# A change to a kernel

A Trainium2 kernel in raw Bass. Each change is traced through the code before it is run; then its result is given, and at the end why.

## The inputs

From the reference program:

~~~python
D_MODEL = 1024
BATCH = 1
SEQ = 2048
DEPTH = 1
CHUNK = 64
ROPE_THETA = 10000.0
EPS = 1e-6
NEG_INF = -1e30
ATT_HEAD_DIM = 64
ATT_WIDTH = D_MODEL // 2
ATT_HEADS = ATT_WIDTH // ATT_HEAD_DIM
ATT_KV_HEADS = ATT_HEADS // 4
ATT_GROUP = ATT_HEADS // ATT_KV_HEADS
KV_WIDTH = ATT_KV_HEADS * ATT_HEAD_DIM
WINDOW = 128
WINDOW_CHUNKS = WINDOW // CHUNK
WIN_KEYS = WINDOW_CHUNKS * CHUNK
HGRN_WIDTH = D_MODEL - ATT_WIDTH
HGRN_EXPAND = 128
HGRN_HEADS = HGRN_WIDTH // HGRN_EXPAND
HGRN_HEAD_K = HGRN_EXPAND
HGRN_HEAD_V = HGRN_WIDTH // HGRN_HEADS
D_MIX = ATT_WIDTH + HGRN_WIDTH
_IN_SIZES = (ATT_WIDTH, KV_WIDTH, KV_WIDTH, ATT_WIDTH,
             HGRN_WIDTH, HGRN_WIDTH, HGRN_WIDTH, HGRN_WIDTH)
P_IN = int(sum(_IN_SIZES))
SPLIT_POINTS = tuple(int(v) for v in np.cumsum(_IN_SIZES)[:-1])
kernel_name = "hybrid_swa_sink_hgrn2_block"
_drawn_inputs = setup_inputs
def setup_inputs(seed: int = 0) -> dict:
    key = jax.random.key(seed)
    ks = jax.random.split(key, 8)
    x = jax.random.normal(ks[0], (BATCH, SEQ, D_MODEL), jnp.float32)
    w_norm_pre = 1.0 + 0.01 * jax.random.normal(ks[1], (DEPTH, D_MODEL), jnp.float32)
    w_in = jax.random.normal(ks[2], (DEPTH, D_MODEL, P_IN), jnp.float32) * D_MODEL ** -0.5
    attn_sinks = 0.5 * jax.random.normal(ks[3], (DEPTH, ATT_HEADS), jnp.float32)
    hgrn_lb = 0.1 * jax.random.normal(ks[4], (DEPTH + 1, HGRN_WIDTH), jnp.float32)
    hgrn_norm = 1.0 + 0.01 * jax.random.normal(ks[5], (DEPTH, HGRN_HEAD_V), jnp.float32)
    w_out = jax.random.normal(ks[6], (DEPTH, D_MIX, D_MODEL), jnp.float32) * D_MIX ** -0.5
    w_norm_post = 1.0 + 0.01 * jax.random.normal(ks[7], (DEPTH, D_MODEL), jnp.float32)
    return {"x": x, "w_norm_pre": w_norm_pre, "w_in": w_in, "attn_sinks": attn_sinks,
            "hgrn_lb": hgrn_lb, "hgrn_norm": hgrn_norm, "w_out": w_out,
            "w_norm_post": w_norm_post}
def setup_inputs(seed=0):
    import zlib
    import numpy as np
    out = dict(_drawn_inputs(seed))
    spreads = {}
    factors = {'w_norm_pre': 3.397, 'attn_sinks': 64.0, 'hgrn_norm': 37.797, 'w_norm_post': 46.243}
    for name, (base, spread) in spreads.items():
        noise = np.random.default_rng([zlib.crc32(name.encode()), seed]).standard_normal(out[name].shape)
        drawn = base * np.exp(spread * noise) if base else spread * noise
        out[name] = __import__('jax').numpy.asarray(drawn.astype(out[name].dtype))
    for name, factor in factors.items():
        out[name] = (out[name] * factor).astype(out[name].dtype)
    return out
~~~

## The kernel

This version passes the check below. Parts that the changes do not touch are left out, as marked.

~~~python
import math
from contextlib import ExitStack
import numpy as np
import concourse.bass as bass
from concourse import mybir
FP32 = mybir.dt.float32
FP32R = mybir.dt.float32r
INT32 = mybir.dt.int32
ALU = mybir.AluOpType
ACT = mybir.ActivationFunctionType
AX = mybir.AxisListType
P = 128
SEQ, D_MODEL = 2048, 1024
N = 512
TILES = SEQ // N
KT = D_MODEL // P
CHUNK = 64
CHUNKS = N // CHUNK
PAIRS = N // P
HEADS = 4
QT = 4
EPS = 1e-6
NEG_INF = -1e30
SCALE = 0.125
ROPE_THETA = 10000.0
K_TILE, V_TILE = 0, 1
Q0, Z0 = 2, 2 + QT
H0 = Z0 + QT
OUT0 = H0 + 4 * HEADS
WT = OUT0 + KT
ROPE_TILES = [K_TILE] + [Q0 + j for j in range(QT)]
RAW_SLOTS = 4
SPLIT_SLOT = [s for r in (4, 4, 4, 4, 4, 4, 4, 3, 3) for s in range(r)]
FAST = 2
T_TILES = 8
B11, B21, B12, B22 = OUT0, OUT0 + 2, OUT0 + 4, OUT0 + 6
T1, T3, T2, T4 = WT, WT + 2, WT + 4, WT + 6
P1A, P1B, P7A, P7B, P2A, P6A, P4A, P2B, P6B, P4B, P5A, P5B, P3A, P3B = range(OUT0, OUT0 + 14)
FAST_ROWS = [B11, B11 + 1, T3, T3 + 1, B21, T2, T4, B21 + 1, T2 + 1, T4 + 1, T1, T1 + 1, B22, B22 + 1]
FAST_WT = OUT0 + len(FAST_ROWS)
SPLIT_SLOT = SPLIT_SLOT * FAST + [w % 4 for w in range(FAST_WT)] * (TILES - FAST)
assert WT == 34 and OUT0 == 26 and FAST_WT % 4 == 0 and FAST == 2
UNITS = [(w, k, i) for w, ks in ((P1A, (0, 1)), (P1B, (2, 3)), (P7A, (0, 1)), (P7B, (2, 3)), (P2A, (0, 1)), (P6A, (0, 1)), (P4A, (0, 1)))
         for k in ks for i in range(2)]
UNITS += [(w, k, i) for w in (P2B, P6B, P4B) for k in (2, 3) for i in range(2)]
UNITS += [(P5A, k, i) for k in (0, 1) for i in range(2)] + [(P5B, k, i) for i in range(2) for k in (2, 3)]
UNITS += [(w, k, i) for i in range(2) for w, ks in ((P3A, (0, 1)), (P3B, (2, 3))) for k in ks]
S1, S2, S4 = range(3)
def index(t, w):
    return t * WT + w if t < FAST else FAST * WT + (t - FAST) * FAST_WT + w
def where(i):
    t, w = divmod(i, WT)
    return (t, w) if t < FAST else (FAST + (i - FAST * WT) // FAST_WT, (i - FAST * WT) % FAST_WT)
def tiles_of(t):
    return WT if t < FAST else FAST_WT
def rows_of(t, w):
    return FAST_ROWS[w - OUT0] if t >= FAST and w >= OUT0 else w
SCORES0 = Z0 + 2
PAIR0 = H0 + 3
XSQ = [s for s in range(PAIR0 + 3, OUT0) if (s - 1 - H0) % 4 != 0][:KT]
MIXA = {SCORES0 + CHUNKS + 4: (0, 1), SCORES0 + CHUNKS + 5: (2, 3)}
H_PARTS = {OUT0 + 1: (0, 1, 2), OUT0 + 2: (3, 4, 5), OUT0 + 3: (6, 7)}
XSUM = 2
V_TURN = SCORES0
V_PLACE = tuple(range(V_TILE + 1, V_TILE + 5))
STORES = ((2, (0, 1), 2), (3, (0,), 3), (3, (1,), 4), (0, (0, 1), 6), (1, (0, 1), 8))
LAST_STORES = STORES[:-1] + ((1, (0,), 7), (1, (1,), 8))
PLAIN_STORES = ((0, (0, 1), 1, 1), (1, (0, 1), 3, 0), (2, (0, 1), 4, 2), (3, (0,), 5, 0), (3, (1,), 6, 0))
SUMS_IN = (FAST - 1, H0 + 8), (FAST, 5)
SUMS_OUT = ((FAST - 1, WT - 2, 0), (FAST, 0, 2)), ((FAST, H0, 0), (FAST, H0 + 2, 2))
SUMS_AT = 5
RES_AT = ((WT - 3, WT - 1),) * FAST + ((None, None),) * (TILES - FAST - 1) + ((H0, H0 + 1),)
def forget(h):
    return H0 + 4 * h
def query(h):
    return H0 + 4 * h + 1
def value(h):
    return H0 + 4 * h + 2
def gate(h):
    return H0 + 4 * h + 3
def out_step(h):
    return gate(h) + (4 if h < HEADS - 1 else 2)
def before(i):
    return next((j for j in range(i - 1, -1, -1) if SPLIT_SLOT[j] == SPLIT_SLOT[i]), None)
def split_at(s):
    return [w for w in (s + 2, s + 3) if w - s == (2 if w % WT in (0, 1, 2, 31, 32, 33) else 3)]
def splits(t, s):
    return [t * WT + w for w in split_at(s) if 3 < t * WT + w < FRESH]
LATE = 6
FRESH = WT + LATE
DVE_LOW = range(4, FRESH)
FIRST_SPLIT = 2
ENTRY = [(w, k - lag, part) for first, last in ((0, 2), (2, 4), (4, 6), (6, 8)) for w in (K_TILE, V_TILE)
         for k in range(first, last + 1) for lag, part in ((0, 0), (1, 1), (1, 2)) if first <= k - lag < last]
Y_POOL = (0, 2)
P_STEP = SCORES0 + 2 * PAIRS - 1
DVE_TURN = 1
FILL = {1: 1, 2: 1}
class Count:
    def __init__(self, sem, per_tile, early=None):
        early = per_tile if early is None else early
        self.sem, self.sizes, self.per_tile = sem, [early] * FAST + [per_tile] * (TILES - FAST), max(early, per_tile)
    def start(self, engine):
        engine.sem_inc(self.sem, self.per_tile)
    def after(self, tile, i):
        assert -self.per_tile <= i < self.sizes[tile]
        return self.per_tile + (sum(self.sizes[:tile]) if tile >= 0 else tile * self.per_tile) + i + 1
def hybrid_block(nc, x, x_rows, weights, cos, sin, vectors, w_post, squares, out, kept):
    ctx = ExitStack()
    with ctx:
        def sb(name, shape, dt=FP32):
            return ctx.enter_context(nc.sbuf_tensor(name, [P] + shape, dt))
        def sem(name):
            return ctx.enter_context(nc.semaphore(name))
        raw_at = (nc.sbuf_base + 31) // 32 * 32
        sb("raw_area", [6, KT, P])
        w_raw = nc.alloc_sbuf_tensor_at("w_raw", [P, RAW_SLOTS, KT, P], FP32, offset=raw_at)
        s_hi, s_lo = (nc.alloc_sbuf_tensor_at(n, [P, 3, QT, 2 * P], FP32R, offset=raw_at + i * 12 * QT * 2 * P)
                      for i, n in enumerate(("s_hi", "s_lo")))
        x_in = sb("x_in", [KT, N])
        h_hi, h_lo = sb("h_hi", [KT, N], FP32R), sb("h_lo", [KT, N], FP32R)
        mix_hi, mix_lo = sb("mix_hi", [KT, N], FP32R), sb("mix_lo", [KT, N], FP32R)
        w_hi, w_lo = (sb(n, [max(SPLIT_SLOT) + 1, KT, P], FP32R) for n in ("w_hi", "w_lo"))
        q_gate = sb("q_gate", [2 * QT, N])
        queries = q_gate[:, 0:QT, :].rearrange("p q n -> p (q n)").rearrange(
            "p (h c j n) -> p h c j n", h=2, c=CHUNKS, j=2)
        p_flip = q_gate[:, 0:2, :].rearrange("p q (b n) -> p (q b) n", n=P)
        k_t = sb("k_t", [2, PAIRS + 1, CHUNK])
        k_slots = k_t[:, :, :, :].rearrange("p s i n -> p (s i) n")
        v_t = sb("v_t", [N])
        cos_t, sin_t = sb("cos_t", [N]), sb("sin_t", [N])
        f_a, f_b, f_c, f_d = (sb(f"f_{c}", [N]) for c in "abcd")
        g_a, g_b = sb("g_a", [N]), sb("g_b", [N])
        q_even, k_mid = sb("q_even", [N]), sb("k_mid", [N])
        q_mid = (q_even, v_t)
        v_r, z_r, h_mix = sb("v_r", [N]), sb("z_r", [N]), sb("h_mix", [N])
        probs_at = (nc.sbuf_base + 31) // 32 * 32
        probs = sb("probs", [8, P])
        probs_t = sb("probs_t", [8, P])
        t_probs = nc.alloc_sbuf_tensor_at("t_probs", [P, 2, 2, N], FP32R, offset=probs_at)
        t_more = nc.alloc_sbuf_tensor_at("t_more", [P, 2, 2, N], FP32R, offset=raw_at + 4 * RAW_SLOTS * KT * P)
        v_win = sb("v_win", [CHUNKS, P])
        kv_tok = sb("kv_tok", [2, N])
        v_spare = probs[:, PAIRS:, :].rearrange("p q n -> p (q n)")
        a_t = sb("a_t", [N])
        carry = sb("carry", [HEADS, P])
        read_state = sb("read_state", [PAIRS, P])
        x_sq, x_acc, x_scale = sb("x_sq", [N]), sb("x_acc", [N]), sb("x_scale", [N])
        reset = sb("reset", [N])
        ones_r = sb("ones_r", [P], FP32R)
        ones = ones_r[:, :].bitcast(FP32)
        sq_in = sb("sq_in", [2, P])
        ident = sq_in[:, 0, :]
        causal = sq_in[:, 1, :].bitcast(INT32)
        w_post_t = sb("w_post_t", [2, N])
        vec = sb("vec", [KT + 1 + 2 * HEADS + 8])
        w_pre, w_head = vec[:, 0:KT], vec[:, KT:KT + 1]
        lb_in, sink_in = vec[:, KT + 1:KT + 1 + 2 * HEADS], vec[:, KT + 1 + 2 * HEADS:]
        bounds = sb("bounds", [5 * HEADS])
        lb, lb_rest = bounds[:, 0:HEADS], bounds[:, HEADS:2 * HEADS]
        lb_e, lb_m = bounds[:, 2 * HEADS:4 * HEADS], bounds[:, 4 * HEADS:]
        sink8 = sb("sink8", [8])
        g_mid = sb("g_mid", [PAIRS])
        to_mid, to_end = sb("to_mid", [2, PAIRS]), sb("to_end", [2, PAIRS])
        to_next = sb("to_next", [PAIRS - 1])
        s_stats = sb("s_stats", [5, 8])
        top, s_max, s_sum, s_inv, sink_d = (s_stats[:, i, :] for i in range(5))
        o_sq, o_scale = v_r, v_r
        o_sq_hi, o_sq_lo = mix_hi[:, KT - 1, :], mix_lo[:, KT - 1, :]
        pair_state = probs[:, 0:PAIRS, :]
        a11, a21 = q_gate[:, QT:, 0:2 * P], q_gate[:, QT:, 2 * P:]
        s3 = q_gate[:, 0:2, :].rearrange("p q (k n) -> p (q k) n", k=2)
        s_tmp = q_gate[:, 2:4, :].rearrange("p q (k n) -> p (q k) n", k=2)[:, 0:3, :]
        p1 = [probs_t[:, 4 * i:4 * i + 4, :].rearrange("p b n -> p (b n)") for i in range(2)]
        u2 = [f_a[:, :], f_b[:, :]]
        u4 = [probs[:, 4 * i:4 * i + 4, :].rearrange("p b n -> p (b n)") for i in range(2)]
        t_hi = [t_more[:, 0, :, :], t_probs[:, 1, :, :], t_more[:, 1, :, :], t_probs[:, 0, :, :]], \
               [mix[:, 2 * i:2 * i + 2, :] for mix in (mix_hi, mix_lo) for i in range(2)]
        y_stats = sb("y_stats", [16])
        y_sq, y_bias, y_scale = y_stats[:, 0:8], y_stats[:, 8:12], y_stats[:, 12:16]
        eps = sb("eps", [1])
        bank = [ctx.enter_context(nc.psum_tensor(f"bank{i}", [P, N], FP32)) for i in range(4)]
        head_b = bank[3]
        score_b, turn_b = (ctx.enter_context(nc.psum_tensor(n, [P, 2, N], FP32)) for n in ("score_b", "turn_b"))
        sum_b, att_o, value_b, out_b = turn_b[:, 0, :], turn_b[:, 0, :], turn_b[:, 1, :], turn_b[:, 1, :]
        def acc(w):
            return bank[w % 4 if w <= query(0) else w % 3]
        y_bank = (score_b[:, 0, :], bank[2], bank[0], bank[1]), (turn_b[:, 0, :], score_b[:, 1, :], turn_b[:, 1, :], head_b)
        x_bank, w_bank = (score_b[:, 0, :], turn_b[:, 0, :]), (bank[2], bank[1])
        y_pair, v_bank = (bank[0], head_b), (turn_b[:, 1, :], score_b[:, 1, :])
        x_quarter = [sem(f"x_quarter{k}") for k in range(0, KT, 2)]
        tables_loaded, x_head = sem("tables_loaded"), sem("x_head")
        w_loaded = [sem(f"w_loaded{i}") for i in range(RAW_SLOTS)]
        w_half = [sem(f"w_half{i}") for i in range(2)]
        hi_half, lo_half = ([sem(f"{n}_half{i}") for i in range(2)] for n in ("hi", "lo"))
        w_saved = [sem(f"w_saved{i}") for i in range(max(SPLIT_SLOT) + 1)]
        w_ready = [sem(f"w_ready{i}") for i in range(max(SPLIT_SLOT) + 1)]
        res_loaded = sem("res_loaded")
        stored = [sem(f"stored{i}") for i in range(2)]
        def count(name, per_tile):
            return Count(sem(name), per_tile)
        tile_done = Count(sem("tile_done"), FAST_WT, WT - 2)
        half_done = Count(sem("half_done"), 3, 0)
        x_summed, y_done, values_turned = count("x_summed", 1), count("y_done", 8), count("values_turned", 1)
        scored, turned, weighed = (count(n, PAIRS) for n in ("scored", "turned", "weighed"))
        kv_turned, a_done, u_done = (count(n, HEADS) for n in ("kv_turned", "a_done", "u_done"))
        o_done, o_summed = count("o_done", HEADS), count("o_summed", HEADS)
        hi_split, swapped = count("hi_split", WT), count("swapped", len(ROPE_TILES))
        gate_ln, gate_sig = (count(n, QT + HEADS) for n in ("gate_ln", "gate_sig"))
        f_ln, f_sig, f_log, f_exp = (count(n, HEADS) for n in ("f_ln", "f_sig", "f_log", "f_exp"))
        p_exp, p_turned, v_win_ready = count("p_exp", PAIRS), count("p_turned", PAIRS), count("v_win_ready", 1)
        kv_ready, o_squared, o_rstd = (count(n, HEADS) for n in ("kv_ready", "o_squared", "o_rstd"))
        mixa_hi, mixh_hi = count("mixa_hi", QT), count("mixh_hi", HEADS)
        x_squared, h_hi_done = count("x_squared", KT), count("h_hi_done", KT)
        y_squared, x_rstd, y_rstd = count("y_squared", 8), count("x_rstd", 1), count("y_rstd", 4)
        act_step = count("act_step", 2 * (QT + HEADS) + 2 * HEADS + HEADS + 1 + 4)
        tile_read = count("tile_read", OUT0)
        roped = count("roped", len(ROPE_TILES))
        gate_arg = count("gate_arg", QT + HEADS)
        f_gate, f_scan = count("f_gate", HEADS), count("f_scan", HEADS)
        a_masked, state_done, carried, o_gated, head_mixed = (count(n, HEADS) for n in ("a_masked", "state_done", "carried", "o_gated", "head_mixed"))
        m_sub, gated = (count(n, PAIRS) for n in ("m_sub", "gated"))
        h_lo_done = count("h_lo_done", KT)
        gate_done = count("gate_done", QT + HEADS)
# ... lines 225 to 231 left out
        t_raw, t_sum, t_high, t_low, t_saved = (sem(n) for n in ("t_raw", "t_sum", "t_high", "t_low", "t_saved"))
        lo_split = count("lo_split", WT)
        k_mid_done, o_low = count("k_mid_done", HEADS), count("o_low", HEADS)
        p_normed = count("p_normed", PAIRS)
# ... lines 236 to 241 left out
        pool_setup = sem("pool_setup")
        def gate_log(t, i):
            return score_b[:, 0, :] if t >= FAST and i == QT + 2 else g_a[:, :]
        def forget_log(t, h):
            return turn_b[:, 0, :] if t >= FAST and h >= 2 else f_a[:, :]
        def forget_gate(t, h):
            return turn_b[:, 0, :] if t >= FAST and h >= 2 else f_b[:, :]
        def loaded(sems, uses, tile, i, n=1):
            return (sems, tile * (16 * n * uses) + 16 * n * (i + 1))
        def wait_raw(engine, i):
            engine.wait_ge(w_loaded[i % RAW_SLOTS], 16 * (i // RAW_SLOTS + 1))
        def uses(slot, start, end):
            return SPLIT_SLOT[start:end].count(slot)
        def wait_saved(engine, i):
            slot = SPLIT_SLOT[i]
            engine.wait_ge(w_saved[slot], 32 * uses(slot, LATE, min(i, FRESH)))
        def wait_slot(engine, i):
            if before(i) is None:
                return
            tile, v = where(before(i))
            if tile >= FAST:
                engine.wait_ge(tile_done.sem, tile_done.after(tile, v))
            elif v in (OUT0 + 3, WT - 1):
                engine.wait_ge(y_done.sem, y_done.after(tile, 3 if v == OUT0 + 3 else 7))
            else:
                engine.wait_ge(tile_done.sem, tile_done.after(tile, v - (v > OUT0 + 3)))
        def wait_split(engine, tile, w):
            slot, i = SPLIT_SLOT[index(tile, w)], index(tile, w)
            if i < FRESH:
                engine.wait_ge(lo_split.sem, lo_split.after(tile, w))
            else:
                engine.wait_ge(w_ready[slot], 32 * uses(slot, FRESH, i + 1))
        def v_tok(t, h):
            return v_spare if t >= DVE_TURN and h % 2 else kv_tok[:, 1, :]
        def blocks_done(t, h):
            return (t - DVE_TURN) * HEADS + h + 1
        def square(ap, i, j):
            return by_pair(ap)[32 * i:32 * i + 32, :, 32 * j:32 * j + 32]
        def state_pairs(t):
            return PAIRS if t + 1 < TILES else PAIRS - 1
        def chunk(c, n=1):
            return slice(c * CHUNK, (c + n) * CHUNK)
        def by_pair(ap):
            return ap.rearrange("p (q n) -> p q n", q=PAIRS)
        def pair(p):
            return slice(p * P, (p + 1) * P)
        block = ctx.enter_context(nc.Block())
        @block.sync
        def _(sp):
            def load_x(tile, k):
                if k == 0:
                    sp.wait_ge(h_lo_done.sem, h_lo_done.after(tile - 1, -1))
                    sp.wait_ge(x_squared.sem, x_squared.after(tile - 1, -1))
                    sp.wait_ge(finished.sem, finished.after(tile - 2, -1))
                    sp.wait_ge(finished_pool.sem, finished_pool.after(tile - 2, -1))
                sp.dma_start(x_in[:, k:k + 2, :],
                             x[bass.ts(tile, P), k * N:(k + 2) * N].rearrange("p (k n) -> p k n", n=N)).then_inc(x_quarter[k // 2], 16)
            def load_raw(i):
                if i >= RAW_SLOTS:
                    sp.wait_ge(lo_split.sem, lo_split.after(0, 0) + i - RAW_SLOTS)
                w, slot = i % WT, i % RAW_SLOTS
                sp.dma_start(w_raw[:, slot, :, :],
                             weights[w * P:(w + 1) * P, :].rearrange("p (k m) -> p k m", k=KT)).then_inc(w_loaded[slot], 16)
            def save_split(i):
                w, slot = i % WT, SPLIT_SLOT[i]
                sp.wait_ge(lo_split.sem, lo_split.after(0, 0) + i)
                for part, rows in ((w_hi, kept[0]), (w_lo, kept[1])):
                    sp.dma_start(rows[w * P:(w + 1) * P, :].rearrange("p (k m) -> p k m", k=KT),
                                 part[:, slot, :, :].bitcast(FP32)).then_inc(w_saved[slot], 16)
            def load_split(tile, w):
                slot, row = SPLIT_SLOT[index(tile, w)], rows_of(tile, w)
                wait_slot(sp, index(tile, w))
                wait_saved(sp, index(tile, w))
                if w == P7A and tile == FAST:
                    sp.wait_ge(t_saved, 16 * 2 * T_TILES)
                for part, rows in ((w_hi, kept[0]), (w_lo, kept[1])):
                    sp.dma_start(part[:, slot, :, :].bitcast(FP32),
                                 rows[row * P:(row + 1) * P, :].rearrange("p (k m) -> p k m", k=KT)).then_inc(w_ready[slot], 16)
            def load_sums(j):
                if j == 0:
                    sp.wait_ge(lo_split.sem, lo_split.after(0, 0) + FRESH - 1)
                else:
                    sp.wait_ge(t_saved, 16 * T_TILES)
                for r, w in enumerate((B11, B21, B12, B22)):
                    sp.dma_start(w_raw[:, r, :, :], weights[(w + j) * P:(w + j + 1) * P, :].rearrange("p (k m) -> p k m", k=KT)).then_inc(t_raw, 16)
            def save_sums(j, first):
                sp.wait_ge(t_high, 4 * j + first + 2)
                sp.wait_ge(t_low, 4 * j + first + 2)
                for r, w in ((0, T1), (2, T3)) if first == 0 else ((3, T2), (1, T4)):
                    rows = slice((w + j) * P, (w + j + 1) * P)
                    sp.dma_start(kept[0][rows, :].rearrange("p (k m) -> p k m", k=2), t_hi[j][r].bitcast(FP32)).then_inc(t_saved, 16)
                    sp.dma_start(kept[1][rows, :].rearrange("p (k m) -> p k m", k=KT), w_raw[:, r, :, :]).then_inc(t_saved, 16)
            def store_y(t, stores):
                for b, cols, pieces in stores:
                    sp.wait_ge(finished.sem, finished.after(t, pieces - 1))
                    sp.dma_start(out[bass.ds(t * N + b * P, P), cols[0] * N:(cols[-1] + 1) * N].rearrange("p (h n) -> p h n", n=N),
                                 q_gate[:, 2 * b + cols[0]:2 * b + cols[-1] + 1, :]).then_inc(stored[b // 2], 16)
            def load_tables(t):
                sp.wait_ge(roped.sem, roped.after(t - 1, -1))
                sp.dma_start(cos_t[:, :], cos[bass.ts(t, P), :]).then_inc(tables_loaded, 16)
                sp.dma_start(sin_t[:, :], sin[bass.ts(t, P), :]).then_inc(tables_loaded, 16)
            def load_residual(t, half):
                k = half * KT // 2
                if t + 1 < TILES:
                    sp.wait_ge(h_lo_done.sem, h_lo_done.after(t + 1, k + KT // 2 - 1))
                else:
                    sp.wait_ge(h_lo_done.sem, h_lo_done.after(t, -1))
                    sp.wait_ge(x_squared.sem, x_squared.after(t, -1))
                    sp.wait_ge(finished.sem, finished.after(t - 1, -1))
                    sp.wait_ge(finished_pool.sem, finished_pool.after(t - 1, -1))
                sp.dma_start(x_in[:, k:k + KT // 2, :].rearrange("p (b h) n -> p b (h n)", h=2),
                             x_rows[bass.ds(t * N + half * 2 * P, 2 * P), :].rearrange("(b p) f -> p b f", p=P)).then_inc(res_loaded, 16)
            def load_half(w, half):
                k = slice(half * KT // 2, (half + 1) * KT // 2)
                sp.dma_start(w_raw[:, w, k, :], weights[w * P:(w + 1) * P, half * KT // 2 * P:(half + 1) * KT // 2 * P].rearrange(
                    "p (k m) -> p k m", m=P)).then_inc(w_half[w] if half == 0 else w_loaded[w], 16)
            def load_first_x(k):
                sp.dma_start(x_in[:, k:k + 2, :], x[0:P, k * N:(k + 2) * N].rearrange("p (k n) -> p k n", n=N)).then_inc(x_quarter[k // 2], 16)
            sp.dma_start(x_in[:, 0, :], x[0:P, 0:N]).then_inc(x_head, 16)
            sp.dma_start(vec[:, :], vectors).then_inc(vec_loaded, 16)
            load_half(K_TILE, 0)
            sp.dma_start(x_in[:, 1, :], x[0:P, N:2 * N]).then_inc(x_quarter[0], 16)
            load_half(V_TILE, 0)
            load_first_x(2)
            load_half(K_TILE, 1)
            load_first_x(4)
            load_half(V_TILE, 1)
            load_first_x(6)
            for t in range(TILES):
                for w in range(tiles_of(t)):
                    i = index(t, w)
                    if FIRST_SPLIT <= i < FRESH:
                        load_raw(i)
                    if LATE + RAW_SLOTS <= i <= FRESH:
                        save_split(i - RAW_SLOTS)
                    if i == FRESH + 1:
                        for late in range(FRESH + 1 - RAW_SLOTS, FRESH):
                            save_split(late)
                    if i >= FRESH:
                        load_split(t, w)
                    if t == 0 and w == RAW_SLOTS:
                        load_tables(0)
                    if w - H0 in range(0, KT, 2) and t + 1 < TILES:
                        load_x(t + 1, w - H0)
                    if w == OUT0 and t + 1 < TILES:
                        load_tables(t + 1)
                    if (t, w) in SUMS_IN:
                        load_sums(SUMS_IN.index((t, w)))
                    for j in range(2):
                        for first in (0, 2):
                            if (t, w, first) in SUMS_OUT[j]:
                                save_sums(j, first)
                    if w == 1 and t > FAST:
                        load_residual(t - 1, 0)
                        load_residual(t - 1, 1)
                    if w == RAW_SLOTS - 1 and t > FAST:
                        store_y(t - 1, STORES)
                    if w == RES_AT[t][0]:
                        load_residual(t, 0)
                    if w == RES_AT[t][1]:
                        load_residual(t, 1)
            store_y(TILES - 1, LAST_STORES)
            sp.wait_ge(stored[0], 32 * TILES + 48)
            sp.wait_ge(stored[1], 48 * TILES + 32)
        @block.tensor
        def _(pe):
            for c in (tile_done, half_done, x_summed, y_done, values_turned, scored, turned, weighed, kv_turned, a_done, u_done, o_done, o_summed):
                c.start(pe)
            def sum_x(tile):
                if tile <= FAST:
                    pe.wait_ge(y_read.sem, y_read.after(tile, -4))
                else:
                    pe.wait_ge(y_posted.sem, y_posted.after(tile, -1))
                if tile:
                    pe.wait_ge(x_low, tile)
                    pe.matmul(sum_b, ones_r[:, :], mix_hi[:, 0, :], start=True, stop=False, skip_group_check=True)
                    pe.matmul(sum_b, ones_r[:, :], mix_lo[:, 0, :], start=False, stop=True,
                              skip_group_check=True).then_inc(x_summed.sem, 1)
                    return
                pe.wait_ge(x_added.sem, x_added.after(tile, KT - 2))
                pe.matmul(sum_b, ones, x_acc[:, :], start=True, stop=True).then_inc(x_summed.sem, 1)
            def products(t, w, m, last):
                k, part = m // 3, m % 3
                s = SPLIT_SLOT[index(t, w)]
                stationary, moving = ((w_hi, h_hi), (w_lo, h_hi), (w_hi, h_lo))[part]
                mm = pe.matmul(acc(w)[:, :], stationary[:, s, k, :], moving[:, k, :],
                               start=(m == 0), stop=(m == 3 * KT - 1), skip_group_check=True)
                if last:
                    mm.then_inc(tile_done.sem, 1)
            def out_product(t, half, k, b, part):
                w = OUT0 + 4 * half + k // 2
                mix, weight = ((mix_hi, w_hi), (mix_lo, w_hi), (mix_hi, w_lo))[part]
                mm = pe.matmul(y_bank[half][b][:, :], mix[:, k, b * P:(b + 1) * P],
                               weight[:, SPLIT_SLOT[index(t, w)], (k % 2) * 4:(k % 2) * 4 + 4, :].rearrange("p a m -> p (a m)"),
                               start=(k == 0 and part == 0), stop=(k == KT - 1 and part == 2), skip_group_check=True)
                if k == KT - 1 and part == 2:
                    mm.then_inc(y_done.sem, 1)
                return mm
            def scores(t, q):
                if q == 0:
                    pe.wait_ge(roped.sem, roped.after(t, QT))
                    if t <= FAST:
                        pe.wait_ge(y_read.sem, y_read.after(t, -1))
                    else:
                        pe.wait_ge(y_posted.sem, y_posted.after(t, -2))
                        pe.wait_ge(y_took.sem, y_took.after(t, -1))
                else:
                    pe.wait_ge(m_sub.sem, m_sub.after(t, q - 1))
                for h in range(HEADS):
                    if gate(h) + 1 == SCORES0 + 2 * q and t < DVE_TURN:
                        pe.wait_ge(kv_ready.sem, kv_ready.after(t, h))
                for odd in range(2):
                    for hp in range(2):
                        for g in range(2):
                            half = slice(64 * g, 64 * g + 64)
                            mm = pe.matmul(score_b[:, g, pair(2 * odd + hp)],
                                           queries[half, hp, 2 * q + odd, :, :].rearrange("p j n -> p (j n)"),
                                           k_slots[half, q:q + PAIRS + odd + 1:PAIRS + odd, :], start=True, stop=True)
                mm.then_inc(scored.sem, 1)
            def turn(t, q):
                pe.wait_ge(gated.sem, gated.after(t, q - 1))
                pe.wait_ge(p_normed.sem, p_normed.after(t, q))
                if q == 0:
                    pe.wait_ge(v_win_ready.sem, v_win_ready.after(t, 0))
                for b in range(8):
                    for j in range(2):
                        half = slice(64 * j, 64 * j + 64)
                        mm = pe.transpose(turn_b[:, j, chunk(b)], probs[half, b, :], ident[half, half])
                mm.then_inc(turned.sem, 1)
            def weigh(t, q):
                pe.wait_ge(p_turned.sem, p_turned.after(t, q))
                if q == PAIRS - 1 and t >= DVE_TURN:
                    pe.wait_ge(gated.sem, gated.after(t, q - 1))
                for odd in range(2):
                    for g in range(2):
                        i = 4 * g + 2 * odd
                        mm = pe.matmul(att_o[64 * g:64 * g + 64, 2 * P * odd:2 * P * (odd + 1)], v_win[:, 2 * q + odd, 64 * g:64 * g + 64],
                                       probs_t[:, i:i + 2, :].rearrange("p h n -> p (h n)"), start=True, stop=True)
                mm.then_inc(weighed.sem, 1)
            def turn_values(t):
                pe.wait_ge(tile_read.sem, tile_read.after(t, V_TILE))
                pe.wait_ge(y_read.sem, y_read.after(t, -2))
                for p in range(PAIRS):
                    mm = pe.transpose(value_b[:, pair(p)], v_t[:, pair(p)], ident)
                mm.then_inc(values_turned.sem, 1)
            def turn_head(t, h):
                pe.wait_ge(m_sub.sem, m_sub.after(t, PAIRS - 1 if gate(h) >= SCORES0 + CHUNKS else (gate(h) - SCORES0) // 2))
                pe.wait_ge(o_rstd.sem, o_rstd.after(t, h - 2))
                for a, src in enumerate((k_mid, v_r)):
                    for p in range(PAIRS):
                        for j in range(2):
                            half = slice(64 * j, 64 * j + 64)
                            mm = pe.transpose(score_b[:, j, chunk(PAIRS * a + p)], src[half, pair(p)], ident[half, half])
                mm.then_inc(kv_turned.sem, 1)
            def head_scores(t, h):
                pe.wait_ge(k_mid_done.sem, k_mid_done.after(t, h))
                pe.wait_ge(tile_read.sem, tile_read.after(t, value(h)))
                if t < DVE_TURN:
                    turn_head(t, h)
                if t + 1 < TILES or h == 0:
                    pe.wait_ge(carried.sem, carried.after(t, h - 1))
                else:
                    pe.wait_ge(state_done.sem, state_done.after(t, h - 1))
                for p in range(PAIRS):
                    mm = pe.matmul(head_b[:, pair(p)], k_mid[:, pair(p)], q_mid[h % 2][:, pair(p)], start=True, stop=True)
                mm.then_inc(a_done.sem, 1)
            def head_states(t, h):
                pe.wait_ge(kv_ready.sem, kv_ready.after(t, h))
                if t >= DVE_TURN:
                    pe.wait_ge(k_blocks, blocks_done(t, h))
                pe.wait_ge(a_masked.sem, a_masked.after(t, h))
                for p in range(state_pairs(t)):
                    mm = pe.matmul(head_b[:, pair(p)], kv_tok[:, 0, pair(p)], v_tok(t, h)[:, pair(p)], start=True, stop=True)
                mm.then_inc(u_done.sem, 1)
            def head_out(t, h):
                pe.wait_ge(state_done.sem, state_done.after(t, h))
# ... lines 518 to 526 left out
            def head_sum(t, h):
                pe.wait_ge(o_low.sem, o_low.after(t, h))
                if t >= DVE_TURN:
                    pe.wait_ge(m_sub.sem, m_sub.after(t, PAIRS - 1))
                    pe.wait_ge(o_rstd.sem, o_rstd.after(t, h - 1))
                pe.matmul(score_b[:, 1, :], ones_r[:, :], o_sq_hi, start=True, stop=False, skip_group_check=True)
                pe.matmul(score_b[:, 1, :], ones_r[:, :], o_sq_lo, start=False, stop=True,
                          skip_group_check=True).then_inc(o_summed.sem, 1)
            def scores_at(t, h):
                if h == 0:
                    return (gate(0), 14) if t < DVE_TURN else (gate(0) + 1, 4)
                return gate(h), (14, 20, 12, 16)[h] if t else (14, 16, 18, 18)[h]
# ... lines 539 to 595 left out
            def unit_waits(t, n, w, k, i):
# ... lines 597 to 607 left out
                if (w, k, i) == (P2A, 0, 1):
                    if t + 1 < TILES:
                        pe.wait_ge(carried.sem, carried.after(t, HEADS - 1))
                    else:
# ... lines 612 to 627 left out
            def unit(t, w, k, i):
# ... lines 629 to 638 left out
                into = w_bank if w in (P7A, P7B) else y_pair if w in (P2A, P2B) else v_bank if w in (P4A, P4B) else x_bank
                slot, half = SPLIT_SLOT[index(t, w)], slice(4 * (k % 2), 4 * (k % 2) + 4)
                for part in range(3):
                    mix, weight = ((hi, w_hi), (lo, w_hi), (hi, w_lo))[part]
# ... lines 643 to 657 left out
            for i in range(6):
                pe.matmul(head_b[:, 0:P], ones, ones, start=True, stop=True)
            for t in range(TILES):
                if t == 0:
                    for w, k, part in ENTRY:
# ... lines 663 to 697 left out
        def _(act):
# ... lines 699 to 703 left out
            def then(tile, instruction):
                instruction.then_inc(act_step.sem, 1)
                act.wait_ge(act_step.sem, act_step.after(tile, links[0]))
                links[0] += 1
            def split_hi(i):
                wait_slot(act, i)
                wait_saved(act, i)
                wait_raw(act, i)
                act.activation(w_hi[:, SPLIT_SLOT[i], :, :], w_raw[:, i % RAW_SLOTS, :, :], ACT.Copy).then_inc(hi_split.sem, 1)
            def log1p_exp(tile, src, dst):
                then(tile, act.activation(dst, src, ACT.Abs))
                then(tile, act.activation(dst, dst, ACT.Exp, scale=-1.0))
                return act.activation(dst, dst, ACT.Ln, bias=1.0)
            def gate_first(t, i):
                act.wait_ge(tile_read.sem, tile_read.after(t, Z0 + i if i < QT else gate(i - QT)))
                act.wait_ge(gate_done.sem, gate_done.after(t, i - 1))
                log1p_exp(t, g_b[:, :], gate_log(t, i)).then_inc(gate_ln.sem, 1)
            def gate_second(t, i):
                act.wait_ge(gate_arg.sem, gate_arg.after(t, i))
                act.activation(g_a[:, :], g_a[:, :], ACT.Exp).then_inc(gate_sig.sem, 1)
            def exp_scores(t, q):
                act.wait_ge(m_sub.sem, m_sub.after(t, q))
                act.activation(sink_d[:, :], sink_d[:, :], ACT.Exp, scale=SCALE)
                act.activation(probs[:, :, :], probs[:, :, :], ACT.Exp, scale=SCALE).then_inc(p_exp.sem, 1)
            def place_probs(t, first, last):
                act.wait_ge(turned.sem, turned.after(t, PAIRS - 1))
                act.wait_ge(weighed.sem, weighed.after(t, PAIRS - 2))
                for n in range(first, last):
                    i, j = slice(n // 4 * 32, n // 4 * 32 + 32), slice(n % 4 * 32, n % 4 * 32 + 32)
                    copy = act.activation(probs_t[j, :, i], p_flip[i, :, j], ACT.Copy)
                if last == 16:
                    copy.then_inc(p_turned.sem, 1)
            def place_values(t, h):
                act.wait_ge(v_blocks, blocks_done(t, h))
                act.wait_ge(o_done.sem, o_done.after(t, h - 2))
                for i in range(4):
                    for j in range(4):
                        copy = act.activation(square(v_tok(t, h), j, i), square(f_d[:, :], i, j), ACT.Copy)
                copy.then_inc(kv_ready.sem, 1)
            def rstd(tile, src, dst, width, bias=eps[:, :]):
                then(tile, act.activation(dst, src, ACT.Ln, scale=1.0 / width, bias=bias))
                return act.activation(dst, dst, ACT.Exp, scale=-0.5)
            def square_x(tile, k):
                act.wait_ge(x_quarter[k // 2], 16 * (tile + 1))
                if k:
                    act.wait_ge(x_added.sem, x_added.after(tile, k - 2))
                dst = x_acc if k == 0 else x_sq
                act.activation(dst[:, :], x_in[:, k, :], ACT.Square).then_inc(x_squared.sem, 1)
            def round_h(tile, k):
                act.activation(h_hi[:, k, :], x_in[:, k, :], ACT.Copy, scale=w_pre[:, k:k + 1]).then_inc(h_hi_done.sem, 1)
            def square_y(t, half, b):
                i = 4 * half + b
                act.wait_ge(y_done.sem, y_done.after(t, i))
                act.wait_ge(y_squared.sem, y_squared.after(t, i - 1))
                act.activation(f_c[:, :], y_bank[half][b][:, :], ACT.Square, accum_out=y_sq[:, i:i + 1]).then_inc(y_squared.sem, 1)
            def keep(t, i, src, dst):
                act.activation(dst, src, ACT.Copy).then_inc(y_kept.sem, 1)
            def square_fast(t, i, src, column):
                act.wait_ge(y_squared.sem, y_squared.after(t, i - 1))
                act.activation(f_c[:, :], src, ACT.Square, accum_out=y_sq[:, column:column + 1]).then_inc(y_squared.sem, 1)
            def scale_of(t, i, b):
                if i == 0:
                    act.wait_ge(y_biased.sem, y_biased.after(t, 0))
                act.wait_ge(y_squared.sem, y_squared.after(t, 4 + i))
                rstd(t, y_sq[:, 4 + b:5 + b], y_scale[:, b:b + 1], D_MODEL, y_bias[:, b:b + 1]).then_inc(y_rstd.sem, 1)
            def sums_high(k):
                act.wait_ge(t_sum, k + 1)
                if k == 4:
                    act.wait_ge(t_saved, 16 * T_TILES)
                r = (0, 2, 3, 1)[k % 4]
                act.activation(t_hi[k // 4][r], w_raw[:, r, :, :].rearrange("p k m -> p (k m)").rearrange("p (k n) -> p k n", k=2), ACT.Copy).then_inc(t_high, 1)
            act.wait_ge(vec_loaded, 16)
            act.wait_ge(x_head, 16)
            def first_hi(w, half):
                k = slice(half * KT // 2, (half + 1) * KT // 2)
                act.wait_ge(w_half[w] if half == 0 else w_loaded[w], 16)
                act.activation(w_hi[:, w, k, :], w_raw[:, w, k, :], ACT.Copy).then_inc(hi_half[w] if half == 0 else hi_split.sem, 1)
# ... lines 781 to 800 left out
            act.activation(lb_e[:, :], lb_e[:, :], ACT.Exp).then_inc(act_setup, 1)
            for t in range(TILES):
                links[0] = 0
                for s in range(WT):
                    q, odd = divmod(s - SCORES0, 2)
                    h, kind = divmod(s - 1 - H0, 4) if H0 < s <= OUT0 else (0, None)
                    z = s - 1 - Z0 if 0 <= s - 1 - Z0 < QT else None
                    if s == XSUM:
                        act.wait_ge(x_summed.sem, x_summed.after(t, 0))
                        rstd(t, sum_b, x_scale[:, :], D_MODEL).then_inc(x_rstd.sem, 1)
                    for k in H_PARTS.get(s, ()) if t + 1 < TILES else ():
                        round_h(t + 1, k)
                    if s == K_TILE + 1:
# ... lines 814 to 923 left out
                    for j in MIXA.get(s, ()) if t < FAST else ():
                        act.wait_ge(gated.sem, gated.after(t, PAIRS - 1))
                        act.activation(mix_hi[:, j, :], q_gate[:, QT + j, :], ACT.Copy).then_inc(mixa_hi.sem, 1)
                    if s in XSQ and t + 1 < TILES:
                        square_x(t + 1, XSQ.index(s))
                    if s == OUT0 + 4 and t < FAST:
# ... lines 930 to 940 left out
                else:
# ... lines 942 to 964 left out
                    scale_of(t, 3, 1)
                if t + 1 < TILES:
                    act.wait_ge(x_added.sem, x_added.after(t + 1, KT - 2))
                    act.activation(mix_hi[:, 0, :], x_acc[:, :], ACT.Copy).then_inc(x_high, 1)
# ... lines 969 to 978 left out
        def _(dve):
# ... lines 980 to 984 left out
            def then(tile, instruction):
                instruction.then_inc(dve_step.sem, 1)
                dve.wait_ge(dve_step.sem, dve_step.after(tile, links[0]))
                links[0] += 1
            def low_h(tile, k):
                dve.wait_ge(h_hi_done.sem, h_hi_done.after(tile, k))
                dve.scalar_tensor_tensor(h_lo[:, k, :], x_in[:, k, :], w_pre[:, k:k + 1], h_hi[:, k, :],
                                         ALU.mult, ALU.subtract).then_inc(h_lo_done.sem, 1)
            def split_lo(i):
                dve.wait_ge(hi_split.sem, hi_split.after(0, 0) + i)
                if i in (DVE_LOW.start, DVE_LOW.stop):
                    dve.wait_ge(lo_split.sem, lo_split.after(0, 0) + i - 1)
                s = SPLIT_SLOT[i]
                dve.tensor_tensor(w_lo[:, s, :, :], w_raw[:, i % RAW_SLOTS, :, :], w_hi[:, s, :, :], ALU.subtract).then_inc(lo_split.sem, 1)
            dve.memset(ones, 1.0).then_inc(dve_setup, 1)
            dve.memset(by_pair(reset[:, :])[:, :, 1:P], 1.0)
# ... lines 1001 to 1003 left out
            def first_lo(w, half):
                k = slice(half * KT // 2, (half + 1) * KT // 2)
                dve.wait_ge(*((hi_half[w], 1) if half == 0 else (hi_split.sem, hi_split.after(0, w))))
                dve.tensor_tensor(w_lo[:, w, k, :], w_raw[:, w, k, :], w_hi[:, w, k, :],
                                  ALU.subtract).then_inc(lo_half[w] if half == 0 else lo_split.sem, 1)
# ... lines 1009 to 1042 left out
            def per_chunk(ap):
                return ap.rearrange("p (c n) -> p c n", n=CHUNK)
# ... lines 1045 to 1063 left out
            def gate_scale(t, w, i):
                dve.wait_ge(tile_done.sem, tile_done.after(t, w))
                dve.wait_ge(gate_done.sem, gate_done.after(t, i - 1))
                dve.tensor_tensor(g_b[:, :], acc(w)[:, :], x_scale[:, :], ALU.mult).then_inc(tile_read.sem, 1)
            def gate_first(t, i):
                dve.wait_ge(gate_ln.sem, gate_ln.after(t, i))
                dve.scalar_tensor_tensor(g_a[:, :], g_b[:, :], 0.0, gate_log(t, i), ALU.min, ALU.subtract).then_inc(gate_arg.sem, 1)
            def gate_second(t, i, dst):
                dve.wait_ge(gate_sig.sem, gate_sig.after(t, i))
                if i < QT:
                    dve.tensor_tensor(dst, g_b[:, :], g_a[:, :], ALU.mult).then_inc(gate_done.sem, 1)
                else:
                    dve.scalar_tensor_tensor(dst, g_b[:, :], w_head, g_a[:, :], ALU.mult, ALU.mult).then_inc(gate_done.sem, 1)
            def mask_head(t, h):
                dve.wait_ge(a_done.sem, a_done.after(t, h))
                if t:
                    dve.tensor_scalar(read_state[:, 0, :], carry[:, h, :], to_mid[:, h % 2, 0:1], None, ALU.mult)
                dve.copy_predicated(by_pair(a_t[:, :]), causal.unsqueeze(1).broadcast_to([P, PAIRS, P]),
                                    by_pair(head_b[:, :])).then_inc(a_masked.sem, 1)
            def carry_head(t, h):
# ... lines 1084 to 1087 left out
                for p in range(1, PAIRS):
# ... lines 1089 to 1095 left out
                    if p < state_pairs(t):
                        then(t, follows)
                if t + 1 < TILES:
                    dve.tensor_scalar(carry[:, h, :], pair_state[:, PAIRS - 1, :], to_end[:, h % 2, PAIRS - 1:], None, ALU.mult).then_inc(carried.sem, 1)
            def turn_keys(t, h):
                dve.wait_ge(k_mid_done.sem, k_mid_done.after(t, h))
                dve.wait_ge(u_done.sem, u_done.after(t, h - 1))
                for i in range(4):
                    for j in range(4):
                        last = dve.transpose(square(kv_tok[:, 0, :], j, i), square(k_mid[:, :], i, j))
                last.then_inc(k_blocks, 1)
            def gate_head(t, h):
                dve.wait_ge(gate_done.sem, gate_done.after(t, QT + h))
                dve.wait_ge(o_squared.sem, o_squared.after(t, h))
                dve.wait_ge(mixh_lo.sem, mixh_lo.after(t, h - 1))
                if t >= FAST:
                    dve.wait_ge(s_made.sem, s_made.after(t, h - 1))
                dve.tensor_tensor(h_mix[:, :], out_b, z_r[:, :], ALU.mult).then_inc(o_gated.sem, 1)
            def mix_head(t, h):
                dve.wait_ge(o_rstd.sem, o_rstd.after(t, h))
                dve.wait_ge(o_gated.sem, o_gated.after(t, h))
                dve.tensor_tensor(h_mix[:, :], h_mix[:, :], o_scale[:, :], ALU.mult).then_inc(head_mixed.sem, 1)
# ... lines 1118 to 1149 left out
            def copy_y(t, half, b):
                dve.wait_ge(y_squared.sem, y_squared.after(t, 4 * half + b))
                dve.tensor_tensor(q_gate[:, 2 * b + half, :], y_bank[half][b][:, :], w_post_t[:, half, :], ALU.mult).then_inc(y_read.sem, 1)
            def sum_head(t, h):
                dve.wait_ge(head_mixed.sem, head_mixed.after(t, h))
                dve.wait_ge(s_low.sem, s_low.after(t, h - 1))
                dve.tensor_tensor(s_tmp[:, S2, :], h_mix[:, 2 * P:], s3[:, h, :], ALU.subtract).then_inc(s_step, 1)
                dve.tensor_tensor(s_tmp[:, S1, :], h_mix[:, 2 * P:], a21[:, h, :], ALU.add)
                dve.wait_ge(s_step, (t - FAST) * HEADS + h + 1)
                dve.tensor_tensor(s_tmp[:, S4, :], h_mix[:, 0:2 * P], s_tmp[:, S2, :], ALU.subtract).then_inc(s_made.sem, 1)
# ... lines 1160 to 1172 left out
            def took(t, i, dst, a, b):
                dve.tensor_tensor(dst, a, b, ALU.add).then_inc(y_took.sem, 1)
            def post(t, i, src, b, half):
                dve.tensor_tensor(q_gate[:, 2 * b + half, :], src, w_post_t[:, half, :], ALU.mult).then_inc(y_posted.sem, 1)
            def finish_y(t, b, half):
                y = q_gate[:, 2 * b + half, :]
                dve.scalar_tensor_tensor(y, y, y_scale[:, b:b + 1], x_in[:, 2 * b + half, :], ALU.mult, ALU.add).then_inc(finished.sem, 1)
            def post_last(t, i):
                dve.wait_ge(y_squared.sem, y_squared.after(t, 6 + i))
                post(t, 6 + i, x_bank[i], i, 1)
            def out_fast(t):
# ... lines 1184 to 1207 left out
                for i in range(2):
                    dve.wait_ge(y_took.sem, y_took.after(t, 6 + i))
                    post(t, 4 + i, u4[i], 2 + i, 1)
                if t + 1 < TILES:
                    for i in range(2):
                        post_last(t, i)
# ... lines 1214 to 1216 left out
                for i, b in enumerate((2, 3, 0, 1)):
                    if t + 1 == TILES and b < 2:
                        post_last(t, b)
                    dve.wait_ge(y_rstd.sem, y_rstd.after(t, i))
                    finish_y(t, b, 0)
                    dve.wait_ge(y_posted.sem, y_posted.after(t, (6, 7, 4, 5)[b]))
                    finish_y(t, b, 1)
            for t in range(TILES):
                links[0] = 0
                for s in range(WT):
                    q, odd = divmod(s - SCORES0, 2)
                    h_of, kind = divmod(s - 1 - H0, 4) if H0 < s <= OUT0 else (0, None)
                    if kind == 3:
                        mask_head(t, h_of)
# ... lines 1231 to 1261 left out
                    if kind == 2:
# ... lines 1263 to 1275 left out
                        for i in splits(t, s - 1) if t == 0 else ():
                            split_lo(i)
                    for k in H_PARTS.get(s, ()) if t + 1 < TILES else ():
                        low_h(t + 1, k)
                    if not odd and 0 <= q < PAIRS:
# ... lines 1281 to 1355 left out
                for b in range(4):
                    if b == 3 and t + 1 < TILES:
                        dve.wait_ge(x_high, t + 1)
                        dve.tensor_tensor(mix_lo[:, 0, :], x_acc[:, :], mix_hi[:, 0, :], ALU.subtract).then_inc(x_low, 1)
# ... lines 1360 to 1368 left out
        def _(pool):
# ... lines 1370 to 1372 left out
            def split_lo(i):
                pool.wait_ge(hi_split.sem, hi_split.after(0, 0) + i)
                if i in (DVE_LOW.start, DVE_LOW.stop):
                    pool.wait_ge(lo_split.sem, lo_split.after(0, 0) + i - 1)
                s = SPLIT_SLOT[i]
                pool.tensor_tensor(w_lo[:, s, :, :], w_raw[:, i % RAW_SLOTS, :, :], w_hi[:, s, :, :], ALU.subtract).then_inc(lo_split.sem, 1)
            def add_x(tile, k):
                pool.wait_ge(x_squared.sem, x_squared.after(tile, k))
                pool.wait_ge(x_added.sem, x_added.after(tile, k - 2))
                pool.tensor_tensor(x_acc[:, :], x_acc[:, :], x_sq[:, :], ALU.add).then_inc(x_added.sem, 1)
# ... lines 1383 to 1387 left out
            pool.wait_ge(lo_split.sem, lo_split.after(0, 3))
            for t in range(TILES):
                for s in range(WT):
                    q, odd = divmod(s - SCORES0, 2)
                    h_of, kind = divmod(s - 1 - H0, 4) if H0 < s <= OUT0 else (0, None)
                    for h in range(HEADS):
                        if s == out_step(h) + 1:
                            pool.wait_ge(o_squared.sem, o_squared.after(t, h))
                            pool.tensor_tensor(o_sq_lo, o_sq[:, :], o_sq_hi, ALU.subtract).then_inc(o_low.sem, 1)
                    if s - 1 in XSQ[1:] and t + 1 < TILES:
                        add_x(t + 1, XSQ.index(s - 1))
                    if t >= FAST and s - 1 in MIXA:
# ... lines 1400 to 1440 left out
def rope_tables():
    half = 32
    inv = np.float32(ROPE_THETA) ** (-np.arange(half, dtype=np.float32) / np.float32(half))
    angle = inv[:, None] * np.arange(SEQ, dtype=np.float32)[None, :]
    cos, sin = np.cos(angle), np.sin(angle)
    cos, sin = np.concatenate([cos] * 4, axis=0), np.concatenate([-sin, sin, -sin, sin], axis=0)
    tiled = lambda a: np.ascontiguousarray(a.reshape(P, TILES, N).transpose(1, 0, 2).reshape(TILES * P, N), dtype=np.float32)
    return tiled(cos), tiled(sin)
def kernel(x, w_norm_pre, w_in, attn_sinks, hgrn_lb, hgrn_norm, w_out, w_norm_post):
    import concourse.bacc as bacc
    from concourse.bass_utils import run_bass_kernel_spmd
    x = np.asarray(x)
    by_tile = x[0].reshape(TILES, N, KT, P).transpose(0, 3, 2, 1).reshape(TILES * P, KT * N)
    cos, sin = rope_tables()
    by_partition = lambda v: np.asarray(v).reshape(-1, P).T
# ... lines 1456 to 1468 left out
    aps = [nc.dram_tensor(name, a.shape, FP32, kind="ExternalInput").ap() for name, a in arrays.items()]
    out = nc.dram_tensor("out", (SEQ, D_MODEL), FP32, kind="ExternalOutput").ap()
    kept = [nc.dram_tensor(f"kept_{part}", ((WT + T_TILES) * P, KT * P), FP32, kind="Internal").ap() for part in ("hi", "lo")]
# ... lines 1472 to 1475 left out
~~~

## The check

Each version is built for the chip and then run in the instruction-level simulator with its race detector on. The run must end, and the outputs must be finite and agree with the reference within bounds. A version can fail by a data race, a semaphore race, a deadlock, NaN or inf, wrong values, a read of memory that it has not written, or a refusal by the build. The simulator fills memory that was never written with NaN and refuses most reads of bytes that still belong to an earlier tile.

## Change 1, to the kernel above

~~~diff
--- before.py
+++ after.py
@@ -38,7 +38,7 @@
 P1A, P1B, P7A, P7B, P2A, P6A, P4A, P2B, P6B, P4B, P5A, P5B, P3A, P3B = range(OUT0, OUT0 + 14)
 FAST_ROWS = [B11, B11 + 1, T3, T3 + 1, B21, T2, T4, B21 + 1, T2 + 1, T4 + 1, T1, T1 + 1, B22, B22 + 1]
 FAST_WT = OUT0 + len(FAST_ROWS)
-SPLIT_SLOT = SPLIT_SLOT * FAST + [w % 4 for w in range(FAST_WT)] * (TILES - FAST)
+SPLIT_SLOT += [w % 4 for w in range(WT)] + [(WT + w) % 4 for w in range(FAST_WT)] * (TILES - FAST)
 assert WT == 34 and OUT0 == 26 and FAST_WT % 4 == 0 and FAST == 2
 UNITS = [(w, k, i) for w, ks in ((P1A, (0, 1)), (P1B, (2, 3)), (P7A, (0, 1)), (P7B, (2, 3)), (P2A, (0, 1)), (P6A, (0, 1)), (P4A, (0, 1)))
          for k in ks for i in range(2)]
@@ -67,7 +67,7 @@
 LAST_STORES = STORES[:-1] + ((1, (0,), 7), (1, (1,), 8))
 PLAIN_STORES = ((0, (0, 1), 1, 1), (1, (0, 1), 3, 0), (2, (0, 1), 4, 2), (3, (0,), 5, 0), (3, (1,), 6, 0))
 SUMS_IN = (FAST - 1, H0 + 8), (FAST, 5)
-SUMS_OUT = ((FAST - 1, WT - 2, 0), (FAST, 0, 2)), ((FAST, H0, 0), (FAST, H0 + 2, 2))
+SUMS_OUT = ((FAST, 0, 0), (FAST, 1, 2)), ((FAST, H0, 0), (FAST, H0 + 2, 2))
 SUMS_AT = 5
 RES_AT = ((WT - 3, WT - 1),) * FAST + ((None, None),) * (TILES - FAST - 1) + ((H0, H0 + 1),)
 def forget(h):
@@ -86,7 +86,7 @@
     return [w for w in (s + 2, s + 3) if w - s == (2 if w % WT in (0, 1, 2, 31, 32, 33) else 3)]
 def splits(t, s):
     return [t * WT + w for w in split_at(s) if 3 < t * WT + w < FRESH]
-LATE = 6
+LATE = 2
 FRESH = WT + LATE
 DVE_LOW = range(4, FRESH)
 FIRST_SPLIT = 2
@@ -374,11 +374,13 @@
                         load_raw(i)
                     if LATE + RAW_SLOTS <= i <= FRESH:
                         save_split(i - RAW_SLOTS)
-                    if i == FRESH + 1:
-                        for late in range(FRESH + 1 - RAW_SLOTS, FRESH):
-                            save_split(late)
+                    if i == FRESH:
+                        save_split(FRESH - 3)
                     if i >= FRESH:
                         load_split(t, w)
+                    if i == FRESH + 1:
+                        for late in (FRESH - 2, FRESH - 1):
+                            save_split(late)
                     if t == 0 and w == RAW_SLOTS:
                         load_tables(0)
                     if w - H0 in range(0, KT, 2) and t + 1 < TILES:
~~~

### Trace

1. Hunks in order.
 - `SPLIT_SLOT`: tile 0 keeps its slots (28..30 on 0,1,2; 31..33 on 0,1,2). Tile 1 becomes w % 4, tiles 2 and 3 (w+2) % 4. `w_hi`, `w_lo`, `w_saved`, `w_ready` are touched.
 - `SUMS_OUT`: the first two `save_sums` move from (1,32),(2,0) to (2,0),(2,1).
 - `LATE` 6 to 2, so `FRESH` 40 to 36 and `DVE_LOW` range(4,36).
 - SP loop: save 33 goes before `load_split` at i=36; saves 34 and 35 go after `load_split` at i=37.

2. Shapes. The list holds 34+34+80 = 148 entries, matching `index(3,39)` = 147. The largest slot is still 3, so no buffer or semaphore array grows.

3. Are all rows saved? The branch `LATE + RAW_SLOTS <= i <= FRESH` runs i = 6..36 and saves 2..32. The added lines save 33, 34, 35. By i % 34 these are rows 2..33, 0, 1: every row once.

4. Does the early save 2 make `lo_split` ambiguous? At i=6 it waits `after(0,0)+2`; `load_raw(6)` just before waits `after(0,0) + 6 - 4`, the same value. No new threshold appears. `split_hi(6)` now needs 32*uses(2,2,6) = 32 on `w_saved[2]`, which save 2 supplies at i=6 with nothing blocking behind it.

5. Fresh tail. `splits(0,32)` gives 34 and `splits(0,33)` gives 35; for t=1 every candidate from s=0 on is at least 36, so none. `split_hi(34)` needs slot 0 saves through 31, issued at i=35. `split_hi(35)` needs slot 1 saves through 32, issued at the top of i=36, ahead of the blocking `load_split`. Saves 32 and 33 need `lo_split` through 33, and split 33 needs save 30, issued at i=34. No cycle.

6. First reload, i=36, slot 2. `before(36)` is 33, so SP waits `y_done.after(0,7)`. `wait_saved` wants every slot 2 save in 2..35, including 33, just issued. Could tile 0's last product need SP beyond this? It needs w33, already split, and both residual halves were issued at w 31 and 33. No.

7. i=37, slot 3: the previous user is 27, and all slot 3 saves were issued earlier. Saves 34 and 35 follow. i=38, slot 0, demands save 34; i=39, slot 1, demands save 35. Both were issued at i=37. Placing them after `load_split(37)` is harmless because that load waits on slot 3 only.

8. DRAM read after write. Row 31 was saved from slot 0 but tile 1 loads it into slot 3, whose `wait_saved` does not cover it. Is it ordered? SP already passed `wait_saved` for i=38, with the full slot 0 count including save 31. Rows 32 and 33 come from slots 1 and 2, covered by SP's waits at 39 and 36. The same in-order SP waits cover tiles 2 and 3, where the slots are rotated.

9. Slot reuse at tile 1's end: 31 follows 27, 32 follows 28, 33 follows 29 (`y_done` 3). Tile 2: w0 follows 30 (`tile_done` entry 29), w1 follows 31, w2 follows 32, w3 follows 33 (`y_done` 7). The `v - (v > OUT0 + 3)` mapping handles each. Tile 3's w0 has slot 2, as does tile 2's w36, again four back. `w_ready` counts from 36 in both `wait_split` and the loads, so the values agree.

10. Do SP's implicit orders survive? `load_x(2)` at (1,10) leans on slot waits: index 44 still follows 40. Tile 2 from w4 on keeps distance four. The residual loads carry explicit `h_lo_done` waits.

11. `save_sums`. Both moves go later, after more weights are loaded, so their waits on `t_high` and `t_low` become easier. By (2,1) eight DMAs give `t_saved` 128, which `load_sums(1)` requires at (2,5) and `sums_high(4)` also requires. Are `t_probs` bytes overwritten while being saved? SP waits 128 at (2,5) before loading w6 of tile 2, before the scores at step 8. The exact softmax guards (softmax_first) and sum_weights are left out; the values they would wait for are unchanged.

12. `load_sums(0)` at (1,18) waits `lo_split` through split 35, the last raw user, so `w_raw` is free.

13. Weighing: the riskiest new access is reading row 31 into slot 3 after a save from slot 0, closed by `wait_saved(sp, ...)` at i=38. The next is the reload at 36, closed by the added save 33. out_plain, unit_waits and sum_weights are left out and leave some doubt. The forecast is a pass.

Verdict before the run: it passes the check (chance of passing: 83 in 100).

### Result

The version passed the check. It also gave the right result on a Trainium2 chip.

## Why change 1 passed

A near version deadlocked:

~~~text
DeadlockException: Deadlock detected!
simulate(): machine quiescent with 10 timeline(s) still parked — deadlock:
  Core 0: SP waits for an instruction of its own.
  Core 0: SP is stuck at I-246 (DMACopy, kernel.py:318): w_saved2 (Sem118) is 256 and must be >= 288. SP I-249 (DMACopy, kernel.py:309) would add 16, but comes 2 instructions after this wait, on the same engine; 1 more instruction would add to it.
  Core 0: PL is stuck at I-9626 (TensorTensor, kernel.py:1396): o_squared (Sem152) is 8 and must be >= 9. ACT I-6171 (Activation, kernel.py:893) would add 1, but comes 154 instructions after I-5957, where ACT is stuck; 11 more instructions would add to it.
[cut]
~~~

From that version to this one:

~~~diff
--- before.py
+++ after.py
@@ -375,9 +375,11 @@
                     if LATE + RAW_SLOTS <= i <= FRESH:
                         save_split(i - RAW_SLOTS)
-                    if i == FRESH + 1:
-                        for late in range(FRESH + 1 - RAW_SLOTS, FRESH):
-                            save_split(late)
+                    if i == FRESH:
+                        save_split(FRESH - 3)
                     if i >= FRESH:
                         load_split(t, w)
+                    if i == FRESH + 1:
+                        for late in (FRESH - 2, FRESH - 1):
+                            save_split(late)
                     if t == 0 and w == RAW_SLOTS:
                         load_tables(0)
~~~

The risky place is the first reload, `load_split` at i=36. It goes to slot 2, and `wait_saved(sp, ...)` needs 32 per slot 2 save between `LATE` = 2 and `FRESH` = 36. Those saves are 2, 6, 10, 14, 18, 22, 26, 30 and 33: nine, so 288. The branch `LATE + RAW_SLOTS <= i <= FRESH` has issued saves only through 32 by then, eight for slot 2, so 256.

The near version kept save 33 in the loop under `if i == FRESH + 1:`, behind that wait on the same queue. Its message shows this: `w_saved2` "is 256 and must be >= 288", and SP I-249, 2 instructions later on the same engine, would add to it. Likely the parked ACT and PL waits follow from weights that SP never loads.

Here `if i == FRESH:` issues `save_split(FRESH - 3)`, which is save 33, before `load_split`. Saves 34 and 35 come after the load at i=37. That load uses slot 3, whose last save is 27, so it needs neither. The loads at 38 and 39 need save 34 in slot 0 and save 35 in slot 1, both already issued.

The deciding rule comes from the code and the message: a wait on an engine's queue cannot depend on an increment issued later on that queue.

The trace in hindsight. The forecast was right. Steps 6 and 7 decided it: step 6 found that the load at 36 needs save 33, "just issued", and step 7 placed saves 34 and 35 before the loads at 38 and 39 that need them. Step 11 left the guards in softmax_first and sum_weights open, and step 13 the omitted parts of out_plain and unit_waits. The pass settles those doubts for the simulator, and the chip run gave the right result.

To carry over. When a change moves slot assignments or the point where saves turn into reloads, count for each slot the saves issued on the queue before the first reload and compare that with the reload's own wait value.
